# A change to a kernel

A Trainium2 kernel in Tile for eight cores. Each change is traced through the code before it is run; then its result is given, and at the end why.

## The inputs

From the reference program:

~~~python
D_MODEL = 2048
BATCH = 1
SEQ = 512
DEPTH = 1
HEAD_DIM = 128
D_MIX = D_MODEL
D_CONV = D_MIX // 4
D_FOX = (3 * D_MIX) // 8
D_NSA = D_MIX - D_CONV - D_FOX
H_FOX = D_FOX // HEAD_DIM
H_NSA = D_NSA // HEAD_DIM
NSA_KV_HEADS = 2
NSA_GROUP = H_NSA // NSA_KV_HEADS
NSA_KV_DIM = NSA_KV_HEADS * HEAD_DIM
CONV_WIDTH = 3
Q_BLOCK = 128
CMP_LEN = 32
CMP_STRIDE = 16
CMP_HIDDEN = 256
SEL_LEN = 64
SEL_TOPK = 16
WINDOW = 512
REL_BUCKETS = 32
REL_MAX_DIST = 128
NORM_EPS = 1e-6
NEG_BIG = -1e30
FORCED_SCORE = 1e4
N_IN = 4 * D_CONV + 4 * D_FOX + H_FOX + 2 * D_NSA + 6 * NSA_KV_DIM + 3 * H_NSA
kernel_name = "hybrid_conv_fox_nsa_trunk"
_drawn_inputs = setup_float32
def setup_float32(seed: int = 0) -> dict:
    key = jax.random.key(0)
    ks = jax.random.split(key, 18)
    f32 = jnp.float32
    def nrm(k, shape, sc):
        return jax.random.normal(k, shape, f32) * sc
    flat_cmp = CMP_LEN * HEAD_DIM
    return {
        'x': nrm(ks[0], (BATCH, SEQ, D_MODEL), 1.0),
        'c': nrm(ks[1], (BATCH, D_MODEL), 1.0),
        'w_ada': nrm(ks[2], (DEPTH, D_MODEL, 3 * D_MODEL), 0.5 * D_MODEL ** -0.5),
        'b_ada': nrm(ks[3], (DEPTH, 3 * D_MODEL), 0.02),
        'pre_norm': 1.0 + nrm(ks[4], (DEPTH, D_MODEL), 0.05),
        'post_norm': 1.0 + nrm(ks[5], (DEPTH, D_MODEL), 0.05),
        'w_in': nrm(ks[6], (DEPTH, D_MODEL, N_IN), D_MODEL ** -0.5),
        'b_forget': jax.random.uniform(ks[7], (DEPTH, H_FOX), f32, 1.0, 4.0),
        'conv_w': nrm(ks[8], (DEPTH, CONV_WIDTH, D_CONV), CONV_WIDTH ** -0.5),
        'cmp_pe_k': nrm(ks[9], (DEPTH, CMP_LEN, HEAD_DIM), 0.5),
        'cmp_w1_k': nrm(ks[10], (DEPTH, flat_cmp, CMP_HIDDEN), flat_cmp ** -0.5),
        'cmp_w2_k': nrm(ks[11], (DEPTH, CMP_HIDDEN, HEAD_DIM), 2.0 * CMP_HIDDEN ** -0.5),
        'cmp_pe_v': nrm(ks[12], (DEPTH, CMP_LEN, HEAD_DIM), 0.5),
        'cmp_w1_v': nrm(ks[13], (DEPTH, flat_cmp, CMP_HIDDEN), flat_cmp ** -0.5),
        'cmp_w2_v': nrm(ks[14], (DEPTH, CMP_HIDDEN, HEAD_DIM), 2.0 * CMP_HIDDEN ** -0.5),
        'w_out': nrm(ks[15], (DEPTH, D_MIX, D_MODEL), D_MIX ** -0.5),
        'rel_bias': nrm(ks[16], (REL_BUCKETS, H_NSA), 0.5),
    }
def setup_float32(seed=0):
    import zlib
    import numpy as np
    out = dict(_drawn_inputs(seed))
    spreads = {}
    factors = {'post_norm': 3.658, 'cmp_pe_k': 3.112}
    for name, (base, spread) in spreads.items():
        noise = np.random.default_rng([zlib.crc32(name.encode()), seed]).standard_normal(out[name].shape)
        drawn = base * np.exp(spread * noise) if base else spread * noise
        out[name] = __import__('jax').numpy.asarray(drawn.astype(out[name].dtype))
    for name, factor in factors.items():
        out[name] = (out[name] * factor).astype(out[name].dtype)
    return out
def setup_inputs():
    return {k: jnp.asarray(v).astype(jnp.bfloat16) for k, v in setup_float32(0).items()}
~~~

## The kernel

This version passes the check below. Parts that the changes do not touch are left out, as marked.

~~~python
import math
import numpy as np
import concourse.bass as bass
from concourse import mybir
from concourse.kernels.custom_comms.operand import DstId, remote_transfer
from concourse.libnrt import PhysicalAddress, get_dma_mask_from_physical, logical_to_physical_core_id
F32 = mybir.dt.float32
BF = mybir.dt.bfloat16
AF = mybir.ActivationFunctionType
OP = mybir.AluOpType
AX = mybir.AxisListType
GROUP = [list(range(8))]
NEG = -1.0e30
SCALE = 128 ** -0.5
def input_shard_spec():
    c8 = ("core_a", "core_b", "hbm")
    return {
        "x": (None, c8, None),
        "c": (None, c8),
        "w_ada": (None, c8, None),
        "w_out": (None, None, c8),
        "cmp_w1_k": (None, None, ("core_b", "hbm")),
        "cmp_w1_v": (None, None, ("core_b", "hbm")),
    }
ORDER = """
    fc0-11 zt0 fc12-12 zt1 S0 zm0 S1 max0 S2 exp0 max1 fc13-13 zm1 max2 fc14-14 exp1 fc15-15 norm0
    exp2 S3 norm1 cva0 flip0 S4 cvd0 pt0 fc16-16 norm2 fc17-18 max3 fc19-19 max4 mlp exp3 norm3
    fc20-20 pb fc21-22 hth fc23-23 hid flip1 fc24-24 snd_hid pt1 pv0 flip2 exp4 fc25-25 flip3 pt2
    pv1 norm4 fc26-26 pt3 pv2 pv3 flip4 fc27-27 pt4 ckv pv4 fc28-28 kcvc fc29-29 ymF0 fc30-31
    snd_yF0 Sc cva1 cvd1 S5 snd_cv nmc gpart Pdx max5 Pc S6 exp5 czt gp norm5 S7 snd_gp czv pTc
    flip5 PTc S8 max6 cg0 pt5 max7 pvc0 exp6 pv5 ymN0 max8 exp7 oA0-2 S9 gcol norm6 exp8 oA3-3 norm7
    oA4-5 snd_yN0 flip6 snd_yC0 max9 cg1 flip7 pt6 norm8 exp9 pv6 flip8 ymF1 pt7 oA6-7 norm9 oA8-8
    pt8 oA9-9 pv7 flip9 oA10-10 pvc1 pt9 snd_yF1 oA11-11 snd_yC1 pv8 oA12-12 rtab pv9 oA13-14 ymN1
    oA15-17 snd_yN1 oA18-21 sqA0 oA22-25 snd_ssA0 oA26-29 ggm oA30-31 oB0-1 sqA1 oB2-2 ygA0 oB3-5
    snd_ssA1 ygA1 oB6-9 sstA0 oB10-10 powA0 oB11-13 foA0 oB14-17 sqB0 ygB0 oB18-18 p2pA0 oB19-20
    sstA1 oB21-22 powA1 oB23-23 snd_ssB0 oB24-24 foA1 oB25-30 p2pA1 oB31-31 sqB1 ygB1 sstB0 snd_ssB1
    powB0 foB0 p2pB0 sstB1 powB1 foB1 p2pB1
"""
def _bucket(n):
    n = np.maximum(n, 0)
    nf = np.maximum(n, 16).astype(np.float32)
    large = 16 + (np.log(nf / np.float32(16)).astype(np.float32) / np.float32(math.log(8.0))
                  * np.float32(16)).astype(np.int32)
    return np.where(n < 16, n, np.minimum(large, 31))
def _tables():
    import ml_dtypes
# ... lines 47 to 52 left out
    rev = np.eye(32)[::-1]
    def put(blocks):
        t = np.zeros((128, 128))
        for src, dst in blocks:
            t[32 * src:32 * src + 32, 32 * dst:32 * dst + 32] = rev
        return t
    t0 = put([(3, j) for j in range(4)])
# ... lines 60 to 83 left out
def kernel(tc, ins, outs):
# ... lines 85 to 88 left out
    w_ada = ins["w_ada"][0]
    onehot_d, ident_d, tabs_d, percore_d = [nc.inline_tensor(t, name=f"tab{i}") for i, t in enumerate(_tables())]
    def after(inst, other):
        tc.add_manual_dep(inst.ins, other.ins.name,
                          mybir.DependencyInfo(mybir.DependencyClass.Sync, mybir.DependencyReason.DATA),
                          reason="dma order")
        return inst
# ... lines 96 to 100 left out
    ):
        def ct(shape, dt, name, tag=None):
            return cp.tile(shape, dt, name=name, tag=tag or name)
        def mm(shape, dt, name):
            return pp.tile(shape, dt, name=name, tag="mm", bufs=3)
        def ps(shape, dt, name):
            return pp.tile(shape, dt, name=name, tag="s", bufs=3)
        def pt(shape, dt, name):
            return pp.tile(shape, dt, name=name, tag="pt", bufs=2)
        modall = ct([128, 8, 32], F32, "modall")
        gateall = ct([128, 8, 16], F32, "gateall")
        xr = ct([64, 8, 256], BF, "xr")
        xnT = ct([128, 16, 8, 64], BF, "xnT")
        wfg = ct([128, 8, 48], BF, "wfg")
        kvall = ct([128, 8, 3, 512], BF, "kvall")
        fall = ct([6, 2, 8, 32], F32, "fall")
        hidall = ct([64, 8, 62], BF, "hidall")
        qz = ct([128, 8, 192], BF, "qz")
        cv = ct([128, 8, 136], BF, "cv")
        yall = [ct([128, 16, 8, 32], BF, f"yall{i}") for i in range(2)]
        ssall = [ct([128, 9], F32, f"ssall{i}") for i in range(4)]
        fin = [ct([128, 2, 8, 256], BF, f"fin{i}") for i in range(2)]
        dests = [modall, gateall, xr, xnT, wfg, kvall, fall, hidall, qz, cv, *yall, *ssall, *fin]
        w_v = w_in.rearrange("(k p) c -> p k c", p=128)
        wada_v = w_ada.rearrange("(k p) c -> p k c", p=128)
        with tc.collective(replica_groups=GROUP, shared_outs=[d[:] for d in dests], sems=30) as cc:
            sems = iter(cc.sems)
            def send(dst, src, pat, rearr=False):
                s = next(sems)
                kw = {"rearrange": pat} if rearr else {"repeat": pat}
                inc = cc.remote_dma_broadcast_einops(dst, src, remote_sem=s, **kw)
                cc.wait_inc(s, inc, acquire=[dst])
            xo = ct([64, 2048], BF, "xo")
            nc.sync.dma_start(out=xo[:], in_=x[:, :])
            warm = ct([1, 8], F32, "warm")
            nc.vector.memset(warm[:], 0.0)
            ident = ct([128, 128], BF, "ident")
            c2 = ct([2, 128], BF, "c2")
            nc.scalar.dma_start(out=c2[:], in_=ins["c"][0].rearrange("(k p) -> k p", p=128))
            nc.scalar.activation(warm[:], warm[:], AF.Tanh)
            nc.scalar.dma_start(out=ident[:], in_=ident_d[:, :])
            wada = ct([128, 2, 4096], BF, "wada", "big")
            for q in range(4):
                nc.sync.dma_start(out=wada[:, :, 1024 * q:1024 * q + 1024], in_=wada_v[:, :, 1024 * q:1024 * q + 1024])
            rel = ct([33, 7], BF, "rel")
            nc.vector.memset(rel[:], 0.0)
            nc.vector.memset(rel[32:33, :], NEG)
            small = ct([76, 128], BF, "small")
            pid = nc.sync.partition_id()
            pid_v = nc.vector.partition_id()
            pid_g = nc.gpsimd.partition_id()
            wkv = ct([128, 16, 384], BF, "wkv", "t5")
            off_kv = pid * 384 + 2816 + (pid // 4) * 1542
            cuts = [0, 2, 6, 11, 16]
            def load_kv(q):
                k0, k1 = cuts[q], cuts[q + 1]
                return nc.sync.dma_start(out=wkv[:, k0:k1, :], in_=w_v[:, k0:k1, bass.ds(off_kv, 384)])
            onehot = ct([33, 800], BF, "onehot")
            load_kv(0)
            load_kv(1)
            nc.sync.dma_start(out=onehot[:], in_=onehot_d[:, bass.ds(224 - pid * 32, 800)])
            th = ct([2, 128], F32, "th")
            nc.scalar.activation(th[:], c2[:], AF.Tanh, scale=0.5)
            cs = ct([2, 128], BF, "cs")
            nc.vector.scalar_tensor_tensor(cs[:], th[:], 1.0, c2[:], OP.add, OP.mult)
            bf6 = ct([6, 1], BF, "bf6")
            def small_loads():
                nc.scalar.dma_start(out=small[0:48, :], in_=ins["b_ada"][0].rearrange("(r p) -> r p", p=128))
                nc.scalar.dma_start(out=small[48:64, :], in_=ins["pre_norm"][0].rearrange("(r p) -> r p", p=128))
                nc.scalar.dma_start(out=small[64:76, :], in_=ins["conv_w"][0].rearrange("j (k p) -> (j k) p", p=128))
                nc.scalar.dma_start(out=rel[0:32, 0:6], in_=ins["rel_bias"][:, :])
                nc.scalar.dma_start(out=bf6[:], in_=ins["b_forget"].rearrange("o h -> h o"))
            neghalf = ct([128, 4], F32, "neghalf")
            nc.gpsimd.memset(neghalf[:], -0.5)
            sq = ct([64, 2048], BF, "sq", "t2")
            ss = ct([64, 2], F32, "ss")
            nc.scalar.activation(sq[:, 0:1024], xo[:, 0:1024], AF.Square, accum_out=ss[:, 0:1])
            small_loads()
            nc.vector.scalar_tensor_tensor(sq[:, 1024:2048], xo[:, 1024:2048], 1.0, xo[:, 1024:2048], OP.mult, OP.mult, accum_out=ss[:, 1:2])
            ms = ct([64, 1], F32, "ms")
            nc.vector.tensor_tensor(ms[:], ss[:, 0:1], ss[:, 1:2], OP.add)
            nc.vector.tensor_scalar(ms[:], ms[:], 1.0 / 2048, 1e-6, OP.mult, OP.add)
            rs = ct([64, 1], F32, "rs")
            nc.gpsimd.tensor_tensor(rs[:], ms[:], neghalf[0:64, 0:1], OP.pow)
            pct = pt([128, 2], BF, "pct")
            nc.tensor.transpose(pct[:], cs[:], ident[0:2, 0:2])
# ... lines 187 to 189 left out
            def ada_mm(t0, t1):
                for t in range(t0, t1):
                    for k in range(2):
                        nc.tensor.matmul(pmod[:, t:t + 1], wada[:, k, t * 128:(t + 1) * 128], cT[:, k:k + 1],
                                         start=t == 0 and k == 0, stop=k == 1, skip_group_check=True)
            pwarm = mm([128, 512], F32, "pwarm")
            def spin(n):
                for _ in range(n):
                    nc.tensor.matmul(pwarm[:], ident[:], wada[:, 0, 0:512], start=True, stop=True)
            ada_mm(0, 16)
            xn = ct([64, 2048], BF, "xn", "t4")
# ... lines 201 to 208 left out
            def send_x(q):
                k0, k1 = cuts[q], cuts[q + 1]
                send(xnT[:, k0:k1], xoT[:, k0:k1], "R p t f -> S p t R f")
# ... lines 212 to 235 left out
            vd = nc.dram_tensor("vd", [7, 800], BF)
# ... lines 237 to 249 left out
            FX = ct([128, 768], BF, "FX")
            bx = ct([128, 2, 512], BF, "bx")
            by = ct([64, 2, 512], BF, "by")
            for a in range(2):
                o = 256 * (1 - a)
                nc.sync.dma_start(out=bx[:, a], in_=bass.AP(vd, 800 + o, [[800, 4], [1, 32], [1, 512]]))
                nc.sync.dma_start(out=by[:, a], in_=bass.AP(vd, o, [[4000, 2], [1, 32], [1, 512]]))
            nc.sync.dma_start(out=FX[96:128, 0:512], in_=bass.AP(vd, 800 * 6, [[1, 32], [1, 512]]))
            nc.sync.dma_start(out=FX[96:128, 512:768], in_=bass.AP(vd, 800 * 6 + 256, [[1, 32], [1, 256]]))
            tabs = ct([128, 8, 128], BF, "tabs")
            nc.sync.dma_start(out=tabs[:].rearrange("p a f -> p (a f)"), in_=tabs_d[:, :])
            wco = ct([128, 2, 16, 256], BF, "wco", "big")
            wcv = wco[:, 0]
            wo = wco[:, 1]
            pe = ct([64, 128], BF, "pe")
            nc.sync.dma_start(out=pe[0:32, :], in_=ins["cmp_pe_k"][0])
            nc.sync.dma_start(out=pe[32:64, :], in_=ins["cmp_pe_v"][0])
            def load_cv(q):
                return nc.sync.dma_start(out=wcv[:, 8 * q:8 * q + 8], in_=w_v[:, 8 * q:8 * q + 8, bass.ds(pid * 256, 256)])
            load_cv(0)
            w1 = ct([128, 32, 64], BF, "w1", "t1")
            w2 = ct([64, 2, 4, 128], BF, "w2")
            nc.sync.dma_start(out=w2[:, 0], in_=ins["cmp_w2_k"][0].rearrange("(r h) d -> h r d", h=64))
            nc.sync.dma_start(out=w2[:, 1], in_=ins["cmp_w2_v"][0].rearrange("(r h) d -> h r d", h=64))
            cvs = ct([128, 8, 2, 2, 34], BF, "cvs")
            nc.gpsimd.memset(cvs[:, 0, :, 0, 0:2], 0.0)
            nc.gpsimd.memset(FX[0:96, :], 0.0)
            zero6 = ct([6, 512], F32, "zero6")
            nc.gpsimd.memset(zero6[:], 0.0)
            G = ct([128, 2, 5], F32, "G")
            nc.gpsimd.memset(G[:], 1.0)
            for i in range(4):
                nc.gpsimd.memset(ssall[i][:, 8:9], 1e-6)
            Gc = ct([128, 2, 2], F32, "Gc")
            nc.gpsimd.memset(Gc[:], 0.0)
            kcv = ct([128, 2, 544], BF, "kcv")
            hT = xnT[:].rearrange("p k r f -> p k (r f)")
            kvs = ct([128, 3, 512], BF, "kvs", "t4")
            pk = [mm([128, 512], F32, f"pk{t}") for t in range(3)]
            def kv_mm(k, t):
                nc.tensor.matmul(pk[t][:], wkv[:, k, t * 128:(t + 1) * 128], hT[:, k], start=k == 0, stop=k == 15)
            for k in range(16):
                shift, scale = ash[:, k:k + 1], ash[:, 16 + k:17 + k]
                if k % 4 == 3:
                    nc.scalar.activation(hT[:, k], hT[:, k], AF.Identity, bias=shift, scale=scale)
                else:
                    nc.vector.tensor_scalar(hT[:, k], hT[:, k], scale, shift, OP.mult, OP.add)
                if k == 2:
                    pace = ct([128, 1], BF, "pace")
                    nc.gpsimd.tensor_copy(pace[:], hT[:, 2, 0:1])
                    send_x(3)
                    send(wfg[:], wfgo[:].rearrange("p j c -> p (j c)"), "R p f -> S p R f")
                if k < 12:
                    for t in range(3):
# ... lines 304 to 308 left out
            for a in range(2):
                nc.gpsimd.tensor_copy(how[:, :, a], hT[:, :, bass.ds(256 * a + pid_g * 32, 32)])
            kts = [wp.tile([128, 512], BF, name="kt", tag="kt", bufs=3) for _ in range(3)]
            nc.scalar.copy(kts[0][:], pk[0][:])
# ... lines 313 to 320 left out
            fa = ct([6, 64], F32, "fa")
            nc.scalar.activation(fa[:], fz[:], AF.Abs)
            fe = ct([6, 64], F32, "fe")
            nc.scalar.activation(fe[:], fa[:], AF.Exp, scale=-1.0)
            pg = pt([64, 18], F32, "pg")
            for k in range(16):
                nc.tensor.matmul(pg[:], how[:, k].rearrange("p a f -> p (a f)"), wfgk[:, k, 6:24], start=k == 0, stop=k == 15)
            gt = ct([64, 18], F32, "gt")
            nc.scalar.activation(gt[:], pg[:], AF.Tanh, scale=0.5)
            fl = ct([6, 64], F32, "fl")
            nc.scalar.activation(fl[:], fe[:], AF.Ln, bias=1.0)
            nc.scalar.activation(warm[:], warm[:], AF.Tanh)
            qzs = ct([128, 8, 3, 2, 32], BF, "qzs", "t3")
            def kv_form(t):
                pn_ = pt([128, 512], BF, "pnat")
                for b in range(4):
                    nc.tensor.transpose(pn_[:, b * 128:(b + 1) * 128], kts[t][:, b * 128:(b + 1) * 128], ident[:])
                nc.vector.tensor_scalar(kts[t][:], kts[t][:], percore[:, 4 + t:5 + t], None, OP.mult)
                return nc.vector.scalar_tensor_tensor(kvs[:, t], pn_[:], percore[:, t:t + 1], kts[t][:], OP.mult, OP.add)
            def kv_send(t):
                send(kvall[:, :, t], kvs[:, t], "R p f -> S p R f")
            def qz_mm(pq, t, ks):
                for k in ks:
                    nc.tensor.matmul(pq[:], wqz[:, k, t * 128:(t + 1) * 128], hT[:, k], start=k == 0, stop=k == 15)
            def qz_evac(pq, t):
                v = pq[:].rearrange("p (a s f) -> p s a f", a=2, s=8)
                nc.scalar.activation(qzs[:, 0:4, t], v[:, 0:4], AF.Copy, scale=percore[:, 7:8])
                return nc.vector.tensor_scalar(qzs[:, 4:8, t], v[:, 4:8], percore[:, 7:8], None, OP.mult)
            xc = ct([128, 4, 256], BF, "xc")
            pn = ct([128, 256], BF, "pn")
            wadag = ct([128, 2, 2048], BF, "wadag", "t5")
            pq = ps([128, 512], F32, "pq")
            qz_mm(pq, 0, range(0, 2))
            kv_form(0)
            kv_send(0)
            gs = ct([64, 18], F32, "gs")
            nc.vector.tensor_scalar(gs[:], gt[:], 0.5, 0.5, OP.mult, OP.add)
            gso = ct([64, 18], F32, "gso")
            nc.vector.tensor_scalar(gso[:], gs[:], percore[0:64, 3:4], None, OP.mult)
# ... lines 360 to 362 left out
            nc.vector.tensor_tensor(fs[:].rearrange("p a f -> p (a f)"), fl[:], fm[:], OP.subtract)
            send(fall[:], fs[:], "R p t f -> S p t R f")
            qz_mm(pq, 0, range(2, 8))
            kv_form(1)
            kv_send(1)
            qz_mm(pq, 0, range(8, 12))
            kv2_i = kv_form(2)
            kv_send(2)
            after(load_cv(1), kv2_i)
            send(xr[:], xo[:].rearrange("p (s f) -> p s f", s=8), "R p S f -> S p R f", rearr=True)
            qz_mm(pq, 0, range(12, 16))
            qz_evac(pq, 0)
            ppe = pt([128, 64], BF, "ppe")
            nc.tensor.transpose(ppe[:], pe[:], ident[0:64, 0:64])
            for g in range(2):
                nc.vector.tensor_copy(kcv[:, g, 512:544], ppe[:, bass.ds((pid_v // 4) * 32, 32)])
            kv = kvall[:].rearrange("p r t f -> p (r t) f")
            for a in range(2):
                rows = slice(32 * a, 32 * a + 32)
                for j, (m0, c0) in enumerate([(2, 4), (2, 5), (1, 1), (1, 2)]):
                    nc.gpsimd.tensor_copy(G[32 * j:32 * j + 32, a, m0:m0 + 3], gs[rows, c0:c0 + 13:6])
                    nc.gpsimd.tensor_copy(Gc[32 * j:32 * j + 32, a, 0:1], gso[rows, 3 + 3 * j:4 + 3 * j])
                for j in range(2):
                    nc.gpsimd.tensor_copy(Gc[32 * j:32 * j + 32, a, 1:2], gso[rows, 15 * j:15 * j + 1])
            pq = ps([128, 512], F32, "pq")
            qz_mm(pq, 1, range(16))
            cum = ct([6, 512], F32, "cum")
            nc.vector.tensor_tensor_scan(cum[:], fall[:].rearrange("p a r f -> p (a r f)"), zero6[:], 0.0, OP.add, OP.add)
            r1 = ct([6, 512], F32, "r1")
            nc.vector.tensor_copy(FX[0:6, 0:512], cum[:])
            nc.vector.tensor_tensor(r1[:], cum[:], FX[0:6, 0:512], OP.subtract)
            nc.vector.tensor_copy(FX[32:38, 0:512], r1[:])
            nc.vector.tensor_tensor(r1[:], r1[:], FX[32:38, 0:512], OP.subtract)
            nc.vector.tensor_copy(FX[64:70, 0:512], r1[:])
            nc.vector.tensor_copy(FX[0:96, 512:768], FX[0:96, 0:256])
            qz_evac(pq, 1)
            pq = ps([128, 512], F32, "pq")
            qz_mm(pq, 2, range(16))
            nc.vector.tensor_copy(kcv[:, :, 0:512], kv[:, bass.ds(12 + (pid_v // 4) * 2, 2), :])
            qz_i = qz_evac(pq, 2)
            for i in range(2):
                nc.scalar.copy(xc[64 * i:64 * i + 64], xr[:].rearrange("p (b i) f -> p i b f", i=2)[:, i])
            send(qz[:], qzs[:].rearrange("p s t a f -> p s (t a f)"), "R p S f -> S p R f", rearr=True)
            qzv = qz[:].rearrange("p r (t f) -> p (r t) f", t=3)
            after(nc.sync.dma_start(out=w1[:], in_=ins["cmp_w1_k"][0].rearrange("(l d) h -> d l h", d=128), cond=pid < 4), qz_i)
            nc.sync.dma_start(out=w1[:], in_=ins["cmp_w1_v"][0].rearrange("(l d) h -> d l h", d=128), cond=pid >= 4)
            nc.sync.dma_start(out=wadag[:], in_=wada_v[:, :, 4096:6144])
            nc.sync.dma_start(out=pn[:], in_=ins["post_norm"][:, bass.ds(pid * 256, 256)].to_broadcast([128, 256]))
            pcs = [None, None]
            def conv_mm(n):
                t, k = divmod(n, 16)
                if k == 0:
                    pcs[t] = mm([128, 512], F32, "pc")
                nc.tensor.matmul(pcs[t][:], wcv[:, k, t * 128:(t + 1) * 128], hT[:, k], start=k == 0, stop=k == 15)
            def conv_evac_a(t):
                nc.scalar.copy(cvs[:, 0:4, t, :, 2:34], pcs[t][:].rearrange("p (a s f) -> p s a f", a=2, s=8)[:, 0:4])
            def conv_evac_v(t):
                pcv = pcs[t][:].rearrange("p (a s f) -> p a s f", a=2, s=8)
                nc.vector.tensor_copy(cvs[:, 4:8, t, :, 2:34], pcv.rearrange("p a s f -> p s a f")[:, 4:8])
                nc.vector.tensor_copy(cvs[:, 1:8, t, 0, 0:2], pcv[:, 0, 0:7, 30:32])
                nc.vector.tensor_copy(cvs[:, 1:8, t, 1, 0:2], pcv[:, 1, 0:7, 30:32])
                nc.vector.tensor_copy(cvs[:, 0, t, 1, 0:2], pcv[:, 0, 7, 30:32])
            def conv_send():
                send(cv[:], cvs[:].rearrange("p s t a f -> p s (t a f)"), "R p S f -> S p R f", rearr=True)
            cvv = cv[:].rearrange("p r (t a f) -> p (r t) a f", t=2, a=2)
            zt = ct([128, 12, 64], BF, "zt")
            sz = ct([128, 12, 64], BF, "sz")
            zin = [qzv[:, 6:12], qzv[:, 18:24]]
            def z_tanh(i):
                nc.scalar.activation(zt[:, 6 * i:6 * i + 6], zin[i], AF.Tanh, scale=0.5)
            def z_silu(i):
                nc.gpsimd.tensor_scalar(zt[:, 6 * i:6 * i + 6], zt[:, 6 * i:6 * i + 6], 0.5, 0.5, OP.mult, OP.add)
                nc.gpsimd.tensor_tensor(sz[:, 6 * i:6 * i + 6], zt[:, 6 * i:6 * i + 6], zin[i], OP.mult)
# ... lines 436 to 441 left out
            def fx(a, w):
                return FX[:, 512:512 + w] if a == 0 else FX[:, 0:w]
            def stage_scores(n):
# ... lines 445 to 447 left out
                R = 32 * len(us)
                S = st[n]["S"] = ps([128, w], F32, "S")
# ... lines 450 to 457 left out
            def rows_of(n):
                return 64 if seq[n][1] == 4 else 128
            def stage_max(n):
                R = rows_of(n)
                nm = st[n]["nm"] = wp.tile([128, 1], F32, name="nm", tag="nm", bufs=4)
                nc.vector.tensor_reduce(nm[0:R], st[n]["S"][0:R], AX.X, OP.max, negate=True)
            def stage_exp(n):
                a, i = seq[n]
                R = rows_of(n)
                w = 256 if a == 0 else 512
                P = st[n]["P"] = wp.tile([128, 512], BF, name="P", tag="P", bufs=3)
                sm = st[n]["sm"] = wp.tile([128, 1], F32, name="sm", tag="sm", bufs=4)
                nc.scalar.activation(P[0:R, 0:w], st[n]["S"][0:R], AF.Exp, bias=st[n]["nm"][0:R], accum_out=sm[0:R])
            def stage_norm(n):
                a, i = seq[n]
                R = rows_of(n)
                w = 256 if a == 0 else 512
                rc = wp.tile([128, 1], F32, name="rc", tag="rc", bufs=4)
                nc.vector.reciprocal(rc[0:R], st[n]["sm"][0:R])
                P = st[n]["P"]
                nc.vector.tensor_scalar(P[0:R, 0:w], P[0:R, 0:w], rc[0:R], G[0:R, a, i:i + 1], OP.mult, OP.mult)
            def stage_flip(n):
                a, i = seq[n]
                R = rows_of(n)
                nb = 2 if a == 0 else 4
                pT = st[n]["pT"] = pt([128, 4, 128], BF, "pT")
                P = st[n]["P"]
                for b in range(nb):
                    nc.tensor.transpose(pT[:, b, 0:R], P[0:R, b * 128:(b + 1) * 128], ident[0:R, 0:R])
            def stage_pt(n):
                R = rows_of(n)
                nb = 2 if seq[n][0] == 0 else 4
                PT = st[n]["PT"] = wp.tile([128, 4, 128], BF, name="PT", tag="PT", bufs=3)
                nc.scalar.copy(PT[:, 0:nb, 0:R], st[n]["pT"][:, 0:nb, 0:R])
            def pv_mm(a, dst, lhsT, rhs):
                nc.tensor.matmul(dst, lhsT, rhs, start=not po_open[a], stop=True, skip_group_check=True)
                po_open[a] = True
            def stage_pv(n):
                a, i = seq[n]
                nb = 2 if a == 0 else 4
                PT = st[n]["PT"]
# ... lines 499 to 501 left out
                for b in range(nb):
                    if i in (2, 3):
                        h = us[0][1]
                        for br in range(2):
                            pv_mm(a, po[a][:, 6 + h:8 + h], kv[:, 18 + 4 * br + h // 3, b * 128:(b + 1) * 128],
                                  PT[:, b].rearrange("p (x y f) -> p y x f", x=2, y=2)[:, br])
                    else:
                        for j, (kind, h, br) in enumerate(us):
                            vt = 6 + h if kind == "f" else 18 + 4 * br + h // 3
                            pv_mm(a, po[a][:, h if kind == "f" else 6 + h], kv[:, vt, b * 128:(b + 1) * 128], PT[:, b, 32 * j:32 * j + 32])
            def pv_cmp(a):
                for (xx, j0, h, nh) in [(0, 0, 1, 2), (0, 2, 3, 2), (1, 0, 0, 1), (1, 1, 5, 1)]:
                    pv_mm(a, po[a][:, 6 + h:6 + h + nh], vc[:, h // 3], PTc[:, a, xx, 32 * j0:32 * j0 + 32 * nh])
            def y_mul(a, h0, h1):
                nc.vector.tensor_tensor(yT[:, a, 4 + h0:4 + h1], po[a][:, h0:h1], sz[:, h0:h1, 32 * a:32 * a + 32], OP.mult)
            def y_send(a, t0, t1):
                send(yall[a][:, t0:t1], yT[:, a, t0:t1], "R p t f -> S p t R f")
            py = {}
            order = [list(range(4, 16)) + list(range(4)), list(range(4, 10)) + list(range(4)) + list(range(10, 16))]
            def out_mm(a, n):
                b, i = divmod(n, 16)
                if i == 0:
                    py[a, b] = mm([128, 256], F32, f"py{a}{b}")
                t = order[a][i]
                nc.tensor.matmul(py[a, b][:], yall[a][:, t, 4 * b:4 * b + 4].rearrange("p r f -> p (r f)"), wo[:, t],
                                 start=i == 0, stop=i == 15)
            yg = [ct([128, 2, 256], F32, "yg0", "cum"), ct([128, 2, 256], F32, "yg1", "r1")]
            jk = ct([128, 4, 256], BF, "jk")
            ssl = [ct([128, 1], F32, f"ssl{i}") for i in range(4)]
            sst = [ct([128, 1], F32, f"sst{i}") for i in range(4)]
            rst = [ct([128, 1], F32, f"rst{i}") for i in range(4)]
            ov = out[0].rearrange("(b p) (r f) -> p b r f", p=128, r=8)
            def square(a, b):
                nc.scalar.activation(jk[:, 2 * a + b], py[a, b][:], AF.Square, scale=2048 ** -0.5, accum_out=ssl[2 * a + b][:])
            def send_sum(a, b):
                send(ssall[2 * a + b][:, 0:8], ssl[2 * a + b][:], "R p f -> S p (R f)")
            def gate_y(a, b):
                nc.vector.tensor_tensor(yg[a][:, b], py[a, b][:], gg[:], OP.mult)
            def add_sums(a, b):
                nc.vector.tensor_reduce(sst[2 * a + b][:], ssall[2 * a + b][:], AX.X, OP.add)
            def root(a, b):
                nc.scalar.activation(rst[2 * a + b][:], sst[2 * a + b][:], AF.Sqrt)
            def root_table():
                nc.scalar.activation(warm[:], warm[:], AF.Sqrt)
            def finish(a, b):
                nc.vector.reciprocal(rst[2 * a + b][:], rst[2 * a + b][:])
                nc.vector.scalar_tensor_tensor(fin[a][:, b, 0], yg[a][:, b], rst[2 * a + b][:], xc[:, 2 * a + b], OP.mult, OP.add)
            def store(a, b):
                nc.sync.dma_start(out=ov[:, 2 * a + b], in_=fin[a][:, b], cond=pid == 0)
            def send_first(*blocks):
                ss = [next(sems) for _ in blocks]
                for arm in tc.SwitchCoreId([mybir.EngineType.Pool]):
                    rank = arm.logical % 8
                    chip = [logical_to_physical_core_id(arm.logical - rank + r, arm.node_id_4, trn_type="TRN2") for r in range(8)]
                    pa = PhysicalAddress.from_phys(chip[0])
                    if rank > 0:
                        for s, (a, b) in zip(ss, blocks):
                            cc.remote_dma_fused([remote_transfer(
                                dst_ids=[DstId(rid=pa.rid, pnc=pa.pnc)], remote_sem=s.sem, src=fin[a][:, b, 0], dst=fin[a][:, b, rank],
                                dma_engine_mask=get_dma_mask_from_physical(chip[rank], chip[0]))])
                    else:
                        total = sum(get_dma_mask_from_physical(c, chip[0]).bit_count() for c in chip[1:])
                        for s, (a, b) in zip(ss, blocks):
                            cc.wait_inc(s, total, acquire=[fin[a][:, b, 1:8]])
            cm = {}
            def mlp():
                ph = cm["ph"] = pt([64, 2, 33], F32, "ph")
                for l in range(32):
                    nc.tensor.matmul(ph[:], w1[:, l], kcv[:, :, l:l + 513:16], start=l == 0, stop=l == 31)
            pb = ct([64, 2], F32, "pb")
            hth = ct([64, 2, 31], F32, "hth")
            hb = ct([64, 2, 31], F32, "hb")
            hid = ct([64, 62], BF, "hid")
            def mlp_bias():
                nc.vector.tensor_copy(pb[:, 0:1], cm["ph"][:, 0, 32:33])
                nc.vector.tensor_scalar(pb[:, 1:2], pb[:, 0:1], 0.5, None, OP.mult)
            def mlp_tanh():
                nc.scalar.activation(hth[:], cm["ph"][:, :, 0:31], AF.Tanh, bias=pb[:, 1:2], scale=0.5)
            def mlp_hid():
                nc.vector.tensor_scalar(hb[:], cm["ph"][:, :, 0:31], pb[:, 0:1], None, OP.add)
                hid_i = nc.vector.scalar_tensor_tensor(hid[:].rearrange("p (g n) -> p g n", g=2), hth[:], 1.0, hb[:], OP.add, OP.mult)
                after(nc.sync.dma_start(out=wo, in_=ins["w_out"][0].rearrange("(k p) c -> p k c", p=128)), hid_i)
            kc = ct([128, 62], BF, "kc")
            vc = ct([31, 2, 128], BF, "vc")
            PTc = ct([31, 2, 2, 128], BF, "PTc")
            def cmp_kv():
                pkv = cm["pkv"] = pt([128, 318], F32, "pkv")
                for r in range(4):
                    nc.tensor.matmul(pkv[:, 0:62], w2[:, 0, r], hidall[:, r], start=r == 0, stop=r == 3, skip_group_check=True)
                for g in range(2):
                    for r in range(4):
                        nc.tensor.matmul(pkv[0:31, 62 + 128 * g:190 + 128 * g], hidall[:, 4 + r, g * 31:g * 31 + 31], w2[:, 1, r],
                                         start=False, stop=r == 3, skip_group_check=True)
            def cmp_copy():
                nc.vector.tensor_scalar(kc[:], cm["pkv"][:, 0:62], 0.5, None, OP.mult)
                nc.vector.tensor_scalar(vc[:].rearrange("p g d -> p (g d)"), cm["pkv"][0:31, 62:318], 0.5, None, OP.mult)
            def cmp_scores():
                Sc = cm["Sc"] = pt([128, 2, 2, 31], F32, "Sc")
                for a in range(2):
                    nc.tensor.matmul(Sc[:, a, 0], tabs[:, 6], bx[:, a, 31:512:16], start=a == 0, stop=False, skip_group_check=True)
                    nc.tensor.matmul(Sc[:, a, 1], tabs[0:64, 7], by[:, a, 31:512:16], start=False, stop=False, skip_group_check=True)
                    for xx, j, h in [(0, 0, 1), (0, 1, 2), (0, 2, 3), (0, 3, 4), (1, 0, 0), (1, 1, 5)]:
                        nc.tensor.matmul(Sc[32 * j:32 * j + 32, a, xx], qzv[:, 12 + h, 32 * a:32 * a + 32], kc[:, (h // 3) * 31:(h // 3) * 31 + 31],
                                         start=False, stop=True, tile_position=(0, 32 * j), skip_group_check=True)
# ... lines 606 to 609 left out
            def cmp_max():
                s4 = cm["Sc"][:].rearrange("p a x n -> p (a x) n")
                nc.vector.tensor_reduce(nmc[:], s4, AX.X, OP.max)
                nc.vector.tensor_tensor(Pd[:], s4, nmc[:].unsqueeze(2).to_broadcast([128, 4, 31]), OP.subtract)
            def cmp_exp():
                nc.scalar.activation(Pd[:], Pd[:], AF.Exp)
            def cmp_norm():
                nc.vector.tensor_reduce(smc[:], Pd[:], AX.X, OP.add)
                nc.vector.reciprocal(smc[:], smc[:])
                nc.vector.tensor_tensor(smc[:], smc[:], Gc[:].rearrange("p a x -> p (a x)"), OP.mult)
                nc.vector.tensor_tensor(Pc[:], Pd[:], smc[:].unsqueeze(2).to_broadcast([128, 4, 31]), OP.mult)
            def cmp_flip():
                pTc = cm["pTc"] = pt([31, 4, 128], BF, "pTc")
                for t in range(4):
                    nc.tensor.transpose(pTc[:, t], Pc[:, t], ident[:])
            def cmp_pt():
                nc.scalar.copy(PTc[:].rearrange("p a x f -> p (a x) f"), cm["pTc"][:])
# ... lines 627 to 630 left out
            def conv_gate_t():
                nc.scalar.activation(czt[:], cvv[:, 12:16, :, 2:34], AF.Tanh, scale=0.5)
            def conv_gate_v():
                nc.vector.scalar_tensor_tensor(czt[:], czt[:], 1.0, cvv[:, 12:16, :, 2:34], OP.add, OP.mult)
                nc.vector.scalar_tensor_tensor(czt[:], czt[:], 0.5, cvv[:, 4:8, :, 2:34], OP.mult, OP.mult)
            def conv_gate(a):
                nc.gpsimd.tensor_tensor(cy[:, :, a], cvv[:, 8:12, a], cvv[:, 0:4, a], OP.mult)
                for j in range(3):
                    wj = cw[:, j, :].unsqueeze(2).to_broadcast([128, 4, 32])
                    dst = cz if j == 0 else cz2
                    nc.gpsimd.tensor_tensor(dst[:, :, a], cy[:, :, a, j:j + 32], wj, OP.mult)
                    if j:
                        nc.gpsimd.tensor_tensor(cz[:, :, a], cz[:, :, a], cz2[:, :, a], OP.add)
                nc.gpsimd.tensor_tensor(yT[:, a, 0:4], czt[:, :, a], cz[:, :, a], OP.mult)
            gg = ct([128, 256], F32, "gg")
            gd = nc.dram_tensor("gd", [2, 128], F32)
            gp = ct([128, 16], F32, "gp")
            def gate_part():
                pgc = cm["pgc"] = pt([128, 16], F32, "pgc")
                for t in range(16):
                    for k in range(2):
                        nc.tensor.matmul(pgc[:, t:t + 1], wadag[:, k, t * 128:(t + 1) * 128], cT[:, k:k + 1],
                                         start=t == 0 and k == 0, stop=k == 1, skip_group_check=True)
            def gate_bias():
                nc.vector.tensor_tensor(gp[:], cm["pgc"][:], sc[:, 32:48], OP.add)
            gcol = ct([128, 2], F32, "gcol")
            def gate_row():
                nc.vector.tensor_reduce(gcol[:], gateall[:, :, bass.ds(pid_v * 2, 2)].rearrange("p r t -> p t r"), AX.X, OP.add)
                nc.sync.dma_start(out=gd.rearrange("t p -> p t"), in_=gcol[:])
                nc.sync.dma_start(out=gg[:], in_=gd.rearrange("t p -> (t p)").unsqueeze(0).to_broadcast([128, 256]))
            def gate_norm():
                nc.gpsimd.tensor_tensor(gg[:], gg[:], pn[:], OP.mult)
            def send_y(a, t0, t1):
                return lambda: y_send(a, t0, t1)
            def y_prod(a, h0, h1):
                return lambda: y_mul(a, h0, h1)
            fns = {
                "fc": conv_mm, "cva": conv_evac_a, "cvd": conv_evac_v, "snd_cv": conv_send,
                "zt": z_tanh, "zm": z_silu,
                "S": stage_scores, "max": stage_max, "exp": stage_exp, "norm": stage_norm,
                "flip": stage_flip, "pt": stage_pt, "pv": stage_pv,
                "mlp": mlp, "pb": mlp_bias, "hth": mlp_tanh, "hid": mlp_hid,
                "snd_hid": lambda: send(hidall[:], hid[:], "R p f -> S p R f"),
                "ckv": cmp_kv, "kcvc": cmp_copy, "Sc": cmp_scores, "nmc": cmp_max, "Pdx": cmp_exp,
                "Pc": cmp_norm, "pTc": cmp_flip, "PTc": cmp_pt, "pvc": pv_cmp,
                "gpart": gate_part, "gp": gate_bias, "snd_gp": lambda: send(gateall[:], gp[:], "R p f -> S p R f"),
                "gcol": gate_row, "ggm": gate_norm,
                "ymF0": y_prod(0, 0, 6), "ymF1": y_prod(1, 0, 6), "ymN0": y_prod(0, 6, 12), "ymN1": y_prod(1, 6, 12),
                "snd_yF0": send_y(0, 4, 10), "snd_yF1": send_y(1, 4, 10), "snd_yN0": send_y(0, 10, 16),
                "snd_yN1": send_y(1, 10, 16), "snd_yC0": send_y(0, 0, 4), "snd_yC1": send_y(1, 0, 4),
                "czt": conv_gate_t, "czv": conv_gate_v, "cg": conv_gate,
                "rtab": root_table, "oA": lambda n: out_mm(0, n), "oB": lambda n: out_mm(1, n),
            }
            for a, half in enumerate("AB"):
                for key, fn in [("sq", square), ("yg", gate_y), ("snd_ss", send_sum), ("sst", add_sums), ("pow", root), ("fo", finish)]:
                    fns[key + half] = lambda b, fn=fn, a=a: fn(a, b)
                fns["p2p" + half] = lambda b, a=a: [send_first((a, b)), store(a, b)]
            for word in ORDER.split():
                if word in fns:
                    fns[word]()
                    continue
                name = word.rstrip("0123456789-")
                lo, _, hi = word[len(name):].partition("-")
                for n in range(int(lo), int(hi or lo) + 1):
                    fns[name](n)
~~~

## The check

Each version is built for the chip and then run in the instruction-level simulator with its race detector on. The run must end, and the outputs must be finite and agree with the reference within bounds. A version can fail by a data race, a semaphore race, a deadlock, NaN or inf, wrong values, a read of memory that it has not written, or a refusal by the build. The simulator fills memory that was never written with NaN and refuses most reads of bytes that still belong to an earlier tile. Tile gives a tile its slot at its first write; tiles of one tag take their slots in the order in which the code first writes them, while other ready work may be reordered; a deadlock over slots is found when the kernel is built.

## Change 1, to the kernel above

~~~diff
--- before.py
+++ after.py
@@ -30,11 +30,10 @@
     snd_yF0 Sc cva1 cvd1 S5 snd_cv nmc gpart Pdx max5 Pc S6 exp5 czt gp norm5 S7 snd_gp czv pTc
     flip5 PTc S8 max6 cg0 pt5 max7 pvc0 exp6 pv5 ymN0 max8 exp7 oA0-2 S9 gcol norm6 exp8 oA3-3 norm7
     oA4-5 snd_yN0 flip6 snd_yC0 max9 cg1 flip7 pt6 norm8 exp9 pv6 flip8 ymF1 pt7 oA6-7 norm9 oA8-8
-    pt8 oA9-9 pv7 flip9 oA10-10 pvc1 pt9 snd_yF1 oA11-11 snd_yC1 pv8 oA12-12 rtab pv9 oA13-14 ymN1
-    oA15-17 snd_yN1 oA18-21 sqA0 oA22-25 snd_ssA0 oA26-29 ggm oA30-31 oB0-1 sqA1 oB2-2 ygA0 oB3-5
-    snd_ssA1 ygA1 oB6-9 sstA0 oB10-10 powA0 oB11-13 foA0 oB14-17 sqB0 ygB0 oB18-18 p2pA0 oB19-20
-    sstA1 oB21-22 powA1 oB23-23 snd_ssB0 oB24-24 foA1 oB25-30 p2pA1 oB31-31 sqB1 ygB1 sstB0 snd_ssB1
-    powB0 foB0 p2pB0 sstB1 powB1 foB1 p2pB1
+    pt8 oA9-9 pv7 flip9 oA10-10 pvc1 pt9 snd_yF1 oA11-11 snd_yC1 pv8 oA12-12 rtab pv9 oA13-14 ymN1 oA15-17 snd_yN1
+    oA18-21 sqA0 oA22-29 ggm ygA0 p2pA0 oA30-31 oB0-1 sqA1 ygA1 p2pA1 oB2-17 sqB0 sstA0 powA0 rcA0 fdA0 faA0 fbA0 fpA0 feA0 ftA0
+    stA0 suA0 svA0 ygB0 p2pB0 oB18-31 sstA1 powA1 rcA1 fdA1 sqB1 faA1 fbA1 feA1 ygB1 p2pB1 ftA1 fpA1 stA1 svA1 suA1
+    sstB0 powB0 rcB0 fdB0 faB0 fbB0 fpB0 feB0 ftB0 stB0 svB0 suB0 sstB1 powB1 rcB1 faB1 fbB1 fdB1 fpB1 feB1 ftB1 stB1 svB1 suB1
 """
 def _bucket(n):
     n = np.maximum(n, 0)
@@ -109,7 +108,6 @@
             return pp.tile(shape, dt, name=name, tag="pt", bufs=2)
         modall = ct([128, 8, 32], F32, "modall")
         gateall = ct([128, 8, 16], F32, "gateall")
-        xr = ct([64, 8, 256], BF, "xr")
         xnT = ct([128, 16, 8, 64], BF, "xnT")
         wfg = ct([128, 8, 48], BF, "wfg")
         kvall = ct([128, 8, 3, 512], BF, "kvall")
@@ -119,8 +117,9 @@
         cv = ct([128, 8, 136], BF, "cv")
         yall = [ct([128, 16, 8, 32], BF, f"yall{i}") for i in range(2)]
         ssall = [ct([128, 9], F32, f"ssall{i}") for i in range(4)]
-        fin = [ct([128, 2, 8, 256], BF, f"fin{i}") for i in range(2)]
-        dests = [modall, gateall, xr, xnT, wfg, kvall, fall, hidall, qz, cv, *yall, *ssall, *fin]
+        xall = ct([128, 4, 2048], BF, "xall")
+        ygall = xnT[:].rearrange("p k r f -> p (k r f)").rearrange("p (q r f) -> p q r f", q=4, r=8)
+        dests = [modall, gateall, xnT, wfg, kvall, fall, hidall, qz, cv, *yall, *ssall, xall]
         w_v = w_in.rearrange("(k p) c -> p k c", p=128)
         wada_v = w_ada.rearrange("(k p) c -> p k c", p=128)
         with tc.collective(replica_groups=GROUP, shared_outs=[d[:] for d in dests], sems=30) as cc:
@@ -346,7 +345,23 @@
                 v = pq[:].rearrange("p (a s f) -> p s a f", a=2, s=8)
                 nc.scalar.activation(qzs[:, 0:4, t], v[:, 0:4], AF.Copy, scale=percore[:, 7:8])
                 return nc.vector.tensor_scalar(qzs[:, 4:8, t], v[:, 4:8], percore[:, 7:8], None, OP.mult)
-            xc = ct([128, 4, 256], BF, "xc")
+            def send_first(parts):
+                ss = [next(sems) for _ in parts]
+                for arm in tc.SwitchCoreId([mybir.EngineType.Pool]):
+                    rank = arm.logical % 8
+                    chip = [logical_to_physical_core_id(arm.logical - rank + r, arm.node_id_4, trn_type="TRN2") for r in range(8)]
+                    pa = PhysicalAddress.from_phys(chip[0])
+                    if rank > 0:
+                        for s, (src, slot, _) in zip(ss, parts):
+                            cc.remote_dma_fused([remote_transfer(
+                                dst_ids=[DstId(rid=pa.rid, pnc=pa.pnc)], remote_sem=s.sem, src=src, dst=slot(rank),
+                                dma_engine_mask=get_dma_mask_from_physical(chip[rank], chip[0]))])
+                    else:
+                        total = sum(get_dma_mask_from_physical(c, chip[0]).bit_count() for c in chip[1:])
+                        for s, (_, _, slots) in zip(ss, parts):
+                            cc.wait_inc(s, total, acquire=slots)
+            def send_rows():
+                send_first([(xo[:], lambda r: xall[64 * (r % 2):64 * (r % 2) + 64, r // 2], [xall[64:128, 0], xall[:, 1:4]])])
             pn = ct([128, 256], BF, "pn")
             wadag = ct([128, 2, 2048], BF, "wadag", "t5")
             pq = ps([128, 512], F32, "pq")
@@ -369,7 +384,7 @@
             kv2_i = kv_form(2)
             kv_send(2)
             after(load_cv(1), kv2_i)
-            send(xr[:], xo[:].rearrange("p (s f) -> p s f", s=8), "R p S f -> S p R f", rearr=True)
+            send_rows()
             qz_mm(pq, 0, range(12, 16))
             qz_evac(pq, 0)
             ppe = pt([128, 64], BF, "ppe")
@@ -400,8 +415,7 @@
             qz_mm(pq, 2, range(16))
             nc.vector.tensor_copy(kcv[:, :, 0:512], kv[:, bass.ds(12 + (pid_v // 4) * 2, 2), :])
             qz_i = qz_evac(pq, 2)
-            for i in range(2):
-                nc.scalar.copy(xc[64 * i:64 * i + 64], xr[:].rearrange("p (b i) f -> p i b f", i=2)[:, i])
+            nc.sync.dma_start(out=xall[0:64, 0], in_=xo[:])
             send(qz[:], qzs[:].rearrange("p s t a f -> p s (t a f)"), "R p S f -> S p R f", rearr=True)
             qzv = qz[:].rearrange("p r (t f) -> p (r t) f", t=3)
             after(nc.sync.dma_start(out=w1[:], in_=ins["cmp_w1_k"][0].rearrange("(l d) h -> d l h", d=128), cond=pid < 4), qz_i)
@@ -525,44 +539,34 @@
                 t = order[a][i]
                 nc.tensor.matmul(py[a, b][:], yall[a][:, t, 4 * b:4 * b + 4].rearrange("p r f -> p (r f)"), wo[:, t],
                                  start=i == 0, stop=i == 15)
-            yg = [ct([128, 2, 256], F32, "yg0", "cum"), ct([128, 2, 256], F32, "yg1", "r1")]
             jk = ct([128, 4, 256], BF, "jk")
-            ssl = [ct([128, 1], F32, f"ssl{i}") for i in range(4)]
-            sst = [ct([128, 1], F32, f"sst{i}") for i in range(4)]
-            rst = [ct([128, 1], F32, f"rst{i}") for i in range(4)]
-            ov = out[0].rearrange("(b p) (r f) -> p b r f", p=128, r=8)
-            def square(a, b):
-                nc.scalar.activation(jk[:, 2 * a + b], py[a, b][:], AF.Square, scale=2048 ** -0.5, accum_out=ssl[2 * a + b][:])
-            def send_sum(a, b):
-                send(ssall[2 * a + b][:, 0:8], ssl[2 * a + b][:], "R p f -> S p (R f)")
-            def gate_y(a, b):
-                nc.vector.tensor_tensor(yg[a][:, b], py[a, b][:], gg[:], OP.mult)
-            def add_sums(a, b):
-                nc.vector.tensor_reduce(sst[2 * a + b][:], ssall[2 * a + b][:], AX.X, OP.add)
-            def root(a, b):
-                nc.scalar.activation(rst[2 * a + b][:], sst[2 * a + b][:], AF.Sqrt)
+            sst = [ct([128, 1], F32, f"sst{q}") for q in range(4)]
+            rst = [ct([128, 1], F32, f"rst{q}") for q in range(4)]
+            ov = out[0].rearrange("(q p) c -> p q c", p=128)
+            ygc = ygall.rearrange("p q r f -> p q (r f)")
+            def square(q):
+                nc.scalar.activation(jk[:, q], py[divmod(q, 2)][:], AF.Square, scale=2048 ** -0.5, accum_out=ssall[q][:, 0:1])
+            def gate_y(q):
+                nc.vector.tensor_tensor(ygall[:, q, 0], py[divmod(q, 2)][:], gg[:], OP.mult)
+            def send_block(q):
+                send_first([(ssall[q][:, 0:1], lambda r: ssall[q][:, r:r + 1], [ssall[q][:, 1:8]]),
+                            (ygall[:, q, 0], lambda r: ygall[:, q, r], [ygall[:, q, 1:8]])])
+            def add_sums(q):
+                nc.vector.tensor_reduce(sst[q][:], ssall[q][:], AX.X, OP.add)
+            def root(q):
+                nc.scalar.activation(rst[q][:], sst[q][:], AF.Sqrt)
             def root_table():
                 nc.scalar.activation(warm[:], warm[:], AF.Sqrt)
-            def finish(a, b):
-                nc.vector.reciprocal(rst[2 * a + b][:], rst[2 * a + b][:])
-                nc.vector.scalar_tensor_tensor(fin[a][:, b, 0], yg[a][:, b], rst[2 * a + b][:], xc[:, 2 * a + b], OP.mult, OP.add)
-            def store(a, b):
-                nc.sync.dma_start(out=ov[:, 2 * a + b], in_=fin[a][:, b], cond=pid == 0)
-            def send_first(*blocks):
-                ss = [next(sems) for _ in blocks]
-                for arm in tc.SwitchCoreId([mybir.EngineType.Pool]):
-                    rank = arm.logical % 8
-                    chip = [logical_to_physical_core_id(arm.logical - rank + r, arm.node_id_4, trn_type="TRN2") for r in range(8)]
-                    pa = PhysicalAddress.from_phys(chip[0])
-                    if rank > 0:
-                        for s, (a, b) in zip(ss, blocks):
-                            cc.remote_dma_fused([remote_transfer(
-                                dst_ids=[DstId(rid=pa.rid, pnc=pa.pnc)], remote_sem=s.sem, src=fin[a][:, b, 0], dst=fin[a][:, b, rank],
-                                dma_engine_mask=get_dma_mask_from_physical(chip[rank], chip[0]))])
-                    else:
-                        total = sum(get_dma_mask_from_physical(c, chip[0]).bit_count() for c in chip[1:])
-                        for s, (a, b) in zip(ss, blocks):
-                            cc.wait_inc(s, total, acquire=[fin[a][:, b, 1:8]])
+            def invert(q):
+                nc.vector.reciprocal(rst[q][:], rst[q][:])
+            def norm_add(q, c0):
+                nc.vector.scalar_tensor_tensor(xall[:, q, c0:c0 + 512], ygc[:, q, c0:c0 + 512], rst[q][:], xall[:, q, c0:c0 + 512], OP.mult, OP.add)
+            def norm_scale(q, c0):
+                nc.scalar.activation(ygc[:, q, c0:c0 + 512], ygc[:, q, c0:c0 + 512], AF.Copy, scale=rst[q][:])
+            def add_x(eng, q, c0):
+                eng.tensor_tensor(xall[:, q, c0:c0 + 512], ygc[:, q, c0:c0 + 512], xall[:, q, c0:c0 + 512], OP.add)
+            def store(q, c0, c1):
+                nc.sync.dma_start(out=ov[:, q, c0:c1], in_=xall[:, q, c0:c1], cond=pid == 0)
             cm = {}
             def mlp():
                 ph = cm["ph"] = pt([64, 2, 33], F32, "ph")
@@ -681,10 +685,13 @@
                 "czt": conv_gate_t, "czv": conv_gate_v, "cg": conv_gate,
                 "rtab": root_table, "oA": lambda n: out_mm(0, n), "oB": lambda n: out_mm(1, n),
             }
-            for a, half in enumerate("AB"):
-                for key, fn in [("sq", square), ("yg", gate_y), ("snd_ss", send_sum), ("sst", add_sums), ("pow", root), ("fo", finish)]:
-                    fns[key + half] = lambda b, fn=fn, a=a: fn(a, b)
-                fns["p2p" + half] = lambda b, a=a: [send_first((a, b)), store(a, b)]
+            for key, fn in [("sq", square), ("yg", gate_y), ("p2p", send_block), ("sst", add_sums), ("pow", root), ("rc", invert),
+                            ("fd", lambda q: norm_add(q, 0)), ("fe", lambda q: norm_add(q, 512)),
+                            ("fa", lambda q: norm_scale(q, 1536)), ("fb", lambda q: norm_scale(q, 1024)),
+                            ("ft", lambda q: add_x(nc.vector, q, 1024)), ("fp", lambda q: add_x(nc.gpsimd, q, 1536)),
+                            ("st", lambda q: store(q, 0, 1024)), ("su", lambda q: store(q, 1024, 1536)), ("sv", lambda q: store(q, 1536, 2048))]:
+                fns[key + "A"] = fn
+                fns[key + "B"] = lambda b, fn=fn: fn(2 + b)
             for word in ORDER.split():
                 if word in fns:
                     fns[word]()
~~~

### Trace

1. Diff hunks, in order.
 - `ORDER`: the tail is rewritten. `snd_ss*` and `fo*` go; `rc fd fe fa fb ft fp st su sv` come in.
 - Tiles: `xr` and `fin` go. `xall` [128,4,2048] BF is added as a shared destination, and `ygall` is a view of `xnT` [128,4,8,256].
 - `send_first` moves earlier and takes (src, slot, slots) triples. `send_rows` replaces the all-to-all send of `xr`.
 - `xc` and its copies go; a DMA fills `xall[0:64, 0]` from `xo`.
 - `yg`, `ssl`, `finish` go. `square` writes `ssall[q][:, 0:1]`, `gate_y` writes `ygall[:, q, 0]`, and the tail works on `xall` and `ygc`.
 - `fns` is rebuilt for q = 0..3.

2. Semaphores. The old code took one for `xr`, four for `send_sum`, four for the `fin` blocks: nine. The new code takes one in `send_rows` and two in each of four `send_block` calls: nine. `sems=30` is met as before. Each `s` serves one entry of `parts`, and core 0 waits for `total`, the sum over `chip[1:]` of the mask bit counts. Each peer sends one transfer per `s`, under its own mask. No two transfers of different purpose share a semaphore, so an early completion cannot stand in for another.

3. Space. Removed per partition: `xr` 4096 B, `fin` 2 × 8192 B, `xc` 2048 B. Added: `xall` 16384 B. `yg0`/`yg1` shared the slots `cum` and `r1` at 2048 B each, and `cum` and `r1` still use them. The sum falls.

4. Row placement. Core r holds 64 rows. The old code set `xc[64*i]` from "(b i)", so core 2b+i gives half i of block b. The new slot is `xall[64*(r%2):..., r//2]`: r=1 gives rows 64:128 of block 0, r=4 gives 0:64 of block 2, r=7 gives 64:128 of block 3. Core 0's part is `xall[0:64, 0]` by local DMA, and the acquire list `xall[64:128, 0], xall[:, 1:4]` covers the rest. `ov` is "(q p) c", and r·256+f is the column, as `ygc` flattens it. The layout agrees.

5. Is `xo` still intact when `send_rows` and the DMA read it? It has its own tag. Printed lines only read it after the load; lines 201 to 208 are left out, but the passing code sent the same `xo` at this same point as its residual.

6. Does the aliasing of `ygall` over `xnT` race? Peers write core 0's `ygall[:, q, r]`, bytes from which core 0 reads `hT` in `kv_mm`, `qz_mm`, `pg` (through `how`) and `conv_mm`. A peer issues `p2pA0` only after `ygA0`, which needs `py[0,0]`, the last four of whose 16 matmuls take t = 0..3 of `yall[0]`. Those come from `conv_gate`, which reads `cv`, filled by core 0 among others in `conv_send`. Core 0's `cvs` is evacuated from `pcs[1]` after `fc31`. The Trainium skill's TensorE page says matmuls complete in program order, so the earlier `hT` matmuls end before `fc31`. The `how` copies feed `pg`, an earlier matmul. Local writes of `hT` by VectorE and ScalarE feed the same matmuls. The chain closes through data on every core.

7. On one core, `gate_y` writes `ygall[:, q, 0]` inside `xnT`. Tile tracks the view's bytes against earlier `hT` readers, and `fc31` lies before it in the code. `send_block` reads it on Pool after `ygA0`.

8. The removed waits: `send_sum` made every core receive sums. Now only core 0 waits. Core 0 reads `ssall[q][:, 0:9]` in `add_sums`: column 0 from `square`, 1:8 acquired, 8 from the memset of 1e-6. Each `sst`, `pow`, `rc` of q follows its `p2p` in `ORDER`: `p2pA0 ... sstA0 powA0 rcA0 fdA0`.

9. Tail order. Block A0: `fd` writes columns 0:512, `fa` and `fb` scale 1536: and 1024:, `fp` adds 1536:, `fe` 512:, `ft` 1024:, then stores 0:1024, 1024:1536 and 1536:2048. A1: `ftA1 fpA1` precede `svA1 suA1`, and `feA1` precedes `stA1`. B1: `fa fb fd fp fe ft` precede all stores. Each column range gets norm and add once. `rc` precedes every use of `rst` as a scale.

10. Operands. `fp` on GpSimd takes SBUF bf16 only. In-place operands coincide exactly, so no partial overlap arises. `square` reads PSUM on ScalarE and `gate_y` on VectorE, one tensor input each from PSUM. `mm` has three slots: `py[1,1]` needs the slot of `py[0,1]` or an earlier one, whose `sqA1` and `ygA1` precede `oB16`. `py[1,0]` follows `sqA0 ygA0`. No cycle.

11. Does core 0 hang in the Pool wait? In `send_rows` peers need only sends that core 0 wrote earlier. In `p2pA0` they need the `snd_y*` of half 0, all earlier in `ORDER`. A peer waits for nothing that core 0 issues after that.

12. What do cores 1 to 7 read? `add_sums`, `norm_add` and the rest run unconditionally there. `ssall[q][:, 1:8]` and most of `xall` receive nothing on those cores, since `send_rows` and `send_block` target `chip[0]` only. The old `send_sum` did fill them. So those cores compute with fill NaN.
 Where does it go? `rst`, `ygc` and `xall` on those cores feed only each other and `store`, whose `cond=pid == 0` skips the DMA. No send to core 0 follows: its sources `ssall[q][:, 0:1]` and `ygall[:, q, 0]` are written before, and q's own tail runs after `p2p` of q. Tail q touches `ygc[:, q]` only, so it cannot spoil the source of q+1.
 One care: `fb`/`fa` write `ygc[:, q, 1024:]`, slots 4 to 7, while the outgoing transfer reads slot 0. No clash arises.

13. Precision: `yg` is now bf16 before the norm scale, and the add rounds once more. That is near the rounding of the bf16 output itself.

14. Weighing. Placement, counts, order and aliasing close. The riskiest access is the tail on cores 1 to 7 over columns nobody wrote there; the stated fill is NaN, and `cond=pid == 0` keeps it out of the output. A check of intermediate values on every core would fail it, as NaN or an unwritten read. With the output of core 0 fully formed, a pass is the likelier forecast, with that doubt kept.

Verdict before the run: it passes the check (chance of passing: 57 in 100).

### Result

The version read memory that it had not written, or went out of bounds.

~~~text
concourse.bass_interp.WorkerFailure: Worker process crashed during simulation: 2 (exit code 1), 3 (exit code 1), 4 (exit code 1), 5 (exit code 1), 6 (exit code 1), 7 (exit code 1), 8 (exit code 1)
Worker 2 raised RuntimeError: Attempt to read data for sbuf tensor ssall0_116 (id: 17) accessed memory that's partially uninitialized
(The other workers' errors are in this exception's `raised`, and on stderr.)
~~~

## Trying a fix

Step 12 names it: `ssall0_116` is `ssall[0]`, whose columns 1:8 nothing fills on the seven receiverless cores. `add_sums` there is refused; masking `store` cannot help. `xall` outside `xall[0:64, 0]` has the same hole. The sending arms must fill both locally, since only they lack arriving data.

~~~diff
--- before.py
+++ after.py
@@ -353,4 +353,7 @@
                     pa = PhysicalAddress.from_phys(chip[0])
                     if rank > 0:
+                        for _, _, slots in parts:
+                            for hole in slots:
+                                nc.gpsimd.memset(hole, 0.0)
                         for s, (src, slot, _) in zip(ss, parts):
                             cc.remote_dma_fused([remote_transfer(
~~~

Each sending core now zeroes exactly the ranges core 0 acquires, before its tail reads them; the sources, column 0 and slot 0, stay outside. Core 0 runs no fill, so no local write meets an arriving row. No tile or semaphore is added. The new risks are Pool compute inside the switch arms, how Tile joins it with the acquire of the other arm, and a race in the reuse of `xnT` that the refusal hid. Chance of passing: 72 in 100.

The patched version passed the check.

The run confirms that filling `slots` in the sending arms leaves no unwritten read that the check refuses, and that Tile joins the arms; it was not run on a chip. The fill only quiets the check: the seven cores still run a discarded tail, now with added Pool writes. `ygall[:, q, 1:8]` needed none, since `xnT` there was already written. Running the tail on core 0 alone is another place to mend.

## Why change 1 failed

The rule is the check's own: memory must be written before it is read, on every core that executes the read. Before the change `send_sum` broadcast into `ssall[2 * a + b][:, 0:8]` on every core, and `xc` was copied from an `xr` that every core received.

On a chip the stale sums would feed only `rst`, `ygc` and `xall` there, and `store` has `cond=pid == 0`; by the code, core 0's output is untouched.

The trace in hindsight. Step 12 found the read, but its "So those cores compute with fill NaN" is false of this run: the simulator refused the read of `ssall[0]`. It then asked only whether the NaN could reach the output, and step 14 treated a failure for "an unwritten read" as a doubt. The stated check lists a read of memory that the version has not written as a failure in itself, with no exception for a core whose result is discarded; `cond=pid == 0` on `store` comes after that read and cannot undo it. The printed `add_sums`, the memset of column 8 alone and the single destination in `send_first` were enough to settle it.

Step 6 says peers write core 0's `ygall` after core 0's `fc31`; its chain through `conv_send` does hold.

Step 11 treats `cc.wait_inc` as a wait on Pool. It holds no engine: it makes core 0's later accesses to the acquired buffers wait. Its conclusion that core 0 does not hang stands, and so does what step 8 says of core 0's columns. The patched version leaves both as they were.

To carry over. When an exchange to all cores becomes a send to one core, check every reader that still runs on the others: each byte it reads must have been written on that core, locally or by a transfer that still arrives there, even if the result is discarded.
